# A change to a kernel

A Trainium2 kernel in raw Bass. Each change is traced through the code before it is run; then its result is given, and at the end why.

## The inputs

From the reference program:

~~~python
D_MODEL = 1024
BATCH = 1
SEQ = 512
DEPTH = 1
N_META = 16
ATTN_HEADS = 4
ATTN_HEAD_DIM = 64
ATTN_VALUE_DIM = 2 * ATTN_HEAD_DIM
ATTN_WIDTH = ATTN_HEADS * ATTN_VALUE_DIM
CONV_WIDTH = D_MODEL - ATTN_WIDTH
CONV_K = 3
MIX_WIDTH = ATTN_WIDTH + CONV_WIDTH
IN_PROJ_WIDTH = 3 * ATTN_WIDTH + 3 * CONV_WIDTH
N_EXPERTS = 16
EC_CAPACITY_FACTOR = 2
D_FF_EXPERT = 2 * D_MODEL
ROPE_THETA = 10000.0
Q_BLOCK = 128
NORM_EPS = 1e-6
DEPTH_2 = 2
CHUNK = 64
N_MEM = 256
N_A_LAYERS = DEPTH_2 // 2
N_B_LAYERS = DEPTH_2 - N_A_LAYERS
EPS = 1e-6
M_HEADS = 4
M_HEAD_DIM = D_MODEL // M_HEADS
M_WIDTH = M_HEADS * M_HEAD_DIM
CONV_W = 4
B_HEADS = 8
QK_NOPE = 128
QK_ROPE = 64
QK_HEAD = QK_NOPE + QK_ROPE
V_HEAD = 128
B_WIDTH = B_HEADS * V_HEAD
Q_LORA = 384
KV_LORA = 256
MEM_HEADS = 4
MEM_HEAD_DIM = 128
MEM_WIDTH = MEM_HEADS * MEM_HEAD_DIM
A_IN = 2 * M_WIDTH + 3 * M_WIDTH + 2 * M_HEADS + 2 * MEM_WIDTH
B_IN = Q_LORA + B_WIDTH + 2 * MEM_WIDTH
A_MIX = M_WIDTH + MEM_WIDTH
def setup_inputs(seed=0):
    out = dict(first_inputs(seed))
    for name, value in second_inputs(seed + 1).items():
        if name != "x":
            out[name + "_2"] = value
    return out
def setup_inputs(seed=0):
    import zlib
    import numpy as np
    out = dict(_drawn_inputs(seed))
    spreads = {}
    factors = {'lambda_q1': 8.0,
     'attn_subln_g': 4.578,
     'ffn_norm_g': 4.658,
     'a_norm_2': 6.581,
     'a_conv_b_2': 64.0,
     'a_ig_bias_2': 200.0,
     'a_h_norm_2': 8.0,
     'b_norm_2': 8.0,
     'b_q_lat_norm_2': 8.0,
     'b_q_gain_2': 8.0,
     'kv_norm_2': 8.0,
     'kv_lat_norm_2': 8.0,
     'k_gain_2': 8.0,
     'mem_norm_2': 8.0,
     'mem_q_gain_2': 8.0,
     'mem_k_gain_2': 8.0}
    for name, (base, spread) in spreads.items():
        noise = np.random.default_rng([zlib.crc32(name.encode()), seed]).standard_normal(out[name].shape)
        drawn = base * np.exp(spread * noise) if base else spread * noise
        out[name] = __import__('jax').numpy.asarray(drawn.astype(out[name].dtype))
    for name, factor in factors.items():
        out[name] = (out[name] * factor).astype(out[name].dtype)
    return out
~~~

## The kernel

This version passes the check below. Parts that the changes do not touch are left out, as marked.

~~~python
from contextlib import ExitStack
import numpy as np
import concourse.bass as bass
from concourse import mybir
F32 = mybir.dt.float32
F32R = mybir.dt.float32r
U32 = mybir.dt.uint32
ALU = mybir.AluOpType
ACT = mybir.ActivationFunctionType
AX = mybir.AxisListType
P = 128
D = 1024
KD = D // P
META = 16
SEQ = 512
L1 = META + SEQ
TILES1 = [(i * P, min(P, L1 - i * P)) for i in range(-(-L1 // P))]
TILES2 = [(i * P, P) for i in range(SEQ // P)]
# ... lines 19 to 21 left out
AH, AV = 4, 128
# ... lines 23 to 25 left out
FH = FF // 2
ROUNDS = -(-CAP // 8)
MEM = 256
MH, MDH = 4, 256
MW = MH * MDH
MEMH, MEMD = 4, 128
# ... lines 32 to 46 left out
def fixed_tables():
# ... lines 48 to 57 left out
    after = (i[:, None] > i[None, :])
# ... lines 59 to 68 left out
class Steps:
    def __init__(self, sem):
        self.sem, self.count = sem, 0
    def on(self, engine):
        def step(ins):
            self.count += 1
            ins.then_inc(self.sem, 1)
            engine.wait_ge(self.sem, self.count)
        return step
class Machine:
    def __init__(self, nc, ctx, dram):
        self.nc, self.ctx, self.dram = nc, ctx, dram
        self.stage, self.stage_sems, self.cooling = 0, [], []
# ... lines 82 to 85 left out
        self.ring = self.at("ring", [P, NSLOT, SLOT], self.ring_at)
        self.low_ring = self.ring_at + 6 * SLOT * 4
# ... lines 88 to 95 left out
        self.after = self.masks[:, 3 * P:4 * P]
# ... lines 97 to 104 left out
        self.gate_bias = self.keep("gate_bias", [P, 2 * MH])
        self.arena = self.keep_end
        self.dve_steps = Steps(self.lasting("dve_step"))
# ... lines 108 to 114 stand in the diff
        self.experts_sent = 0
        self.expert_loaded = [self.lasting(f"expert_loaded{i}") for i in range(NPIECE)]
    def lasting(self, name):
        return self.ctx.enter_context(self.nc.semaphore(name))
    def sem(self, name):
        s = self.nc.alloc_semaphore(name)
        self.stage_sems.append(s)
        return s
    def close(self):
        for s in self.cooling:
            self.nc.release_semaphore(s)
        for s in self.stage_sems:
            self.nc.gpsimd.sem_clear(s)
        self.cooling, self.stage_sems = self.stage_sems, []
        self.stage += 1
    def at(self, name, shape, offset, dt=F32):
# ... lines 131 to 149 left out
    def block_view(self, n):
        _, k, cols = self.blocks[n]
        flat = self.ring[:, 3 * (n % 2):3 * (n % 2) + 3, :].rearrange("p a b -> p (a b)")
        return flat[:, 0:k * cols].rearrange("p (k c) -> p k c", k=k)
    def send_blocks(self, sp, upto):
        while self.sent < min(upto, len(self.blocks)):
            n = self.sent
# ... lines 157 to 165 stand in the diff
            half = 1 if j < 8 else 0
            i = j if j < 8 else j - 12
            w = w_up if i % 2 else w_gate
            src = w[0, e, 2 * P * (i // 2):2 * P * (i // 2 + 1), half * FH:(half + 1) * FH]
        else:
            half = 0 if j < 12 else 1
            i = j - 8 if j < 12 else j - 20
            src = w_down[0, e, half * FH + 2 * P * i:half * FH + 2 * P * (i + 1), :]
        if len(src.shape) == 3:
            src = src.rearrange("o (k p) c -> p (o k) c", p=P)
        else:
            src = src.rearrange("(k p) c -> p k c", p=P)
        sp.dma_start(self.pieces[:, slot, :].rearrange("p (k c) -> p k c", k=2), src).then_inc(
# ... lines 179 to 186 left out
def wait_counted(engine, sem, value, passed):
    engine.wait_ge(sem, value)
    engine.sem_inc(passed, 1)
def spread(ap, n):
    p, k = ap.shape
    return ap.unsqueeze(2).to_broadcast([p, k, n])
class Unit:
    def __init__(self, job, u, engine, bank):
# ... lines 195 to 202 stand in the diff
        self.low = m.sem(f"{name}_low")
        self.used = m.sem(f"{name}_used")
        self.ready = m.sem(f"{name}_ready")
        self.out = {"act": m.sem(f"{name}_act_took"), "dve": m.sem(f"{name}_dve_took")}
        self.steps, self.units, self.first_unit = [], [], []
        count, n_ready, ring, last_in = {"act": 0, "dve": 0}, 0, 0, {}
        for j, job in enumerate(jobs):
            _, k, cols = self.block(j)
            n_units = self.main_units(j)
            self.first_unit.append(len(self.units))
# ... lines 213 to 219 stand in the diff
                unit.count = count[unit.engine]
                unit.before = last_in.get(unit.bank)
                last_in[unit.bank] = unit
                assert unit.before is None or unit.before.place <= s0 + self.ns - 1, name
                if unit is new[-1]:
# ... lines 225 to 233 left out
    def block(self, j):
        return self.m.blocks[self.first + j]
    def count_blocks(self):
        last = 0
# ... lines 238 to 241 left out
    def place_splits(self, slots):
        tokens = max(self.tokens(job) for job in self.jobs)
        self.w_split = [self.m.at(f"{self.name}_w{i}", [P, 2, 512], at, F32R) for i, at in enumerate(slots)]
# ... lines 245 to 252 left out
    def wait_low(self, pe, s):
        pe.wait_ge(self.low, self.low_count(s + 1))
    @staticmethod
    def tokens(job):
        return 512 if "split" in job else job["act"].shape[2]
    def main_units(self, j):
        job = self.jobs[j]
        if job["kind"] == "features":
            return -(-self.block(j)[2] // P)
        return len(job["tiles"])
    def psum(self, unit):
        bank = self.m.ps[:, unit.bank, :]
        job = self.jobs[unit.job]
        if job["kind"] == "features":
            return bank[0:min(P, self.block(unit.job)[2]), 0:self.tokens(job)]
        return bank[0:job["tiles"][unit.u][1], 0:self.block(unit.job)[2]]
# ... lines 269 to 274 stand in the diff
            if key in self.jobs[j]:
                return self.jobs[j][key](k)
        return self.a_split[s % self.ns]
    def multiply(self, pe, unit, w, a, first, last):
        job, u = self.jobs[unit.job], unit.u
        cols = self.block(unit.job)[2]
        for i, (x, y) in enumerate(((0, 0), (0, 1), (1, 0))):
            if job["kind"] == "features":
                lhs, rhs = w[:, x, u * P:min((u + 1) * P, cols)], a[:, y, 0:self.tokens(job)]
            else:
                t0, rows = job["tiles"][u]
# ... lines 286 to 312 stand in the diff
        weights = (self.m.block_view(self.first + j)[:, k, :], self.w_split[s % self.ns][:, :, 0:cols])
        if "split" in self.jobs[j]:
            return (weights,)
        tokens = self.tokens(self.jobs[j])
# ... lines 317 to 323 stand in the diff
        for wait in self.jobs[j].get("ready", {}).get(k, ()):
            act.wait_ge(*wait)
        gain = self.jobs[j].get("gain")
        for i, (x, parts) in enumerate(self.operands(s)):
            scale = self.m.col(gain, k) if gain and i == 0 else 1.0
            self.m.nc.scalar.activation(parts[:, 0, :], x, ACT.Copy, scale=scale).then_inc(self.high, 1)
    def lows(self, dve, s):
        j, k = self.steps[s]
        gain = self.jobs[j].get("gain")
        for i, (x, parts) in enumerate(self.operands(s)):
            dve.wait_ge(self.high, self.high_count(s) + i + 1)
            if gain and i == 0:
                ins = self.m.nc.vector.scalar_tensor_tensor(
                    out=parts[:, 1, :], in0=x, scalar=self.m.col(gain, k), in1=parts[:, 0, :].bitcast(F32),
                    op0=ALU.mult, op1=ALU.subtract)
            else:
                ins = self.m.nc.vector.tensor_tensor(parts[:, 1, :], x, parts[:, 0, :].bitcast(F32), ALU.subtract)
            ins.then_inc(self.low, 1)
    def take(self, engine, unit):
        engine.wait_ge(*unit.done)
        ins = self.jobs[unit.job]["take"](None, unit.u, self.psum(unit))
        if ins is None:
# ... lines 346 to 354 stand in the diff
                else:
                    self.lows(engine, s)
            for unit in self.units:
                if unit.place == s and unit.engine == which:
                    self.take(engine, unit)
            for work in (after or {}).get(s, []):
                work()
    def send(self, sp, ahead=2):
        self.m.send_blocks(sp, self.first + len(self.jobs) + ahead)
    def stage(self, ahead=2, tail=None, pe_work=None, act_work=None, dve_work=None, pool_work=None, head=None):
# ... lines 365 to 385 left out
class PairGemm(SplitGemm):
    def place_splits(self, slots):
        self.w_split = [self.m.at(f"{self.name}_w{i}", [P, 2, 256], at, F32R) for i, at in enumerate(slots)]
    @staticmethod
    def tokens(job):
        return L1
    def main_units(self, j):
        return 2 if self.jobs[j]["kind"] == "features" else -(-len(TILES1) // 2)
    def psum(self, unit):
# ... lines 395 to 397 left out
        tiles = TILES1[2 * unit.u:2 * unit.u + 2]
        return pair[0:tiles[0][1], 0:len(tiles), 0:256]
    def multiply(self, pe, unit, w, a, first, last):
        psum, u = self.psum(unit), unit.u
        for i, (x, y) in enumerate(((0, 0), (0, 1), (1, 0))):
            for b in range(psum.shape[1]):
                if self.jobs[unit.job]["kind"] == "features":
                    lhs, rhs = w[:, x, u * P:(u + 1) * P], a[:, y, b * HALF1:(b + 1) * HALF1]
                else:
                    t0, rows = TILES1[2 * u + b]
                    lhs, rhs = a[:, x, t0:t0 + rows], w[:, y, :]
                ins = pe.matmul(psum[:, b, :], lhs, rhs, start=(first and i == 0), stop=(last and i == 2))
        return ins
class FeatureGemm:
    def __init__(self, m, name, kept, takes, pair, slots):
        self.m, self.kept, self.takes = m, kept, takes
        self.ns, self.n_steps = len(slots), 2 * len(takes)
        self.psum = m.ps[:, pair:pair + 2, 0:HALF1]
        self.w_split = [m.at(f"{name}_w{i}", [P, 2, 4, P], at, F32R) for i, at in enumerate(slots)]
        self.high, self.low = m.sem(f"{name}_high"), m.sem(f"{name}_low")
        self.used, self.took = m.sem(f"{name}_used"), m.sem(f"{name}_took")
        self.units = []
        while len(self.units) < len(takes):
            self.units += [(m.taken, c) for c in range(0, m.blocks[m.taken][2], P)]
            m.block_free[m.taken] = (m.stage, self.low, 2 * len(self.units))
            m.taken += 1
    def weights(self, s):
        u, a = divmod(s, 2)
        block, c = self.units[u]
        return self.m.block_view(block)[:, 4 * a:4 * a + 4, c:c + P]
    def high_of(self, act, s):
        if s % 2 == 0 and self.units[s // 2][1] == 0:
            self.m.wait_block(act, self.units[s // 2][0])
        if s >= self.ns:
            act.wait_ge(self.used, s - self.ns + 1)
        self.m.nc.scalar.activation(self.w_split[s % self.ns][:, 0], self.weights(s), ACT.Copy).then_inc(self.high, 1)
# ... lines 434 to 437 left out
    def multiply(self, pe, s):
# ... lines 439 to 450 left out
    def take(self, dve, u):
        dve.wait_ge(self.used, 2 * u + 2)
        self.takes[u](self.psum).then_inc(self.took, 1)
# ... lines 454 to 463 left out
def first_layer_stage(m, tok, hn, qk, v, raw, turns, rot_work, kept, slots, late_slots, mixed, names, at, start_at, scales_at):
# ... lines 465 to 467 left out
    scale = 64.0 ** -0.5
    tok_junk = m.area("n1_junk", [P, D], start_at)
    stage = m.area("gain_rows", [P, 2, P], start_at + 4096)
# ... lines 471 to 484 left out
    tokens = [m.sem(f"tokens{t}_loaded") for t in range(nt)]
# ... lines 486 to 488 left out
    for name, src in names:
# ... lines 490 to 497 left out
    def take_qk(n0, scale=1.0):
# ... lines 499 to 514 left out
    jobs = [dict(kind=kind, act=hn, engine=engine, take=take, early=True) for kind, engine, take in takes]
    jobs[0]["ready"] = {0: [(n1["evicted"], 2 * nt - 1)], 4: [(n1["evicted"], 2 * nt)]}
    for j, job in enumerate(jobs):
# ... lines 518 to 527 left out
    units = [(h, t) for h in range(AH) for t in range(len(TILES1))]
# ... lines 529 to 544 left out
    with nc.Block() as block:
# ... lines 546 to 661 left out
        def _(act):
# ... lines 663 to 686 left out
            def squares():
                act.wait_ge(n1["cleared"], 1)
                nc.scalar.activation(tok_ss[:, 1, 0:1], m.eps[:], ACT.Sqrt)
                for i, t in enumerate(order):
                    n = TILES1[t][1]
                    act.wait_ge(tokens[t], came[t])
                    nc.scalar.activation(tok_junk[0:n, :], tok[0:n, t, :], ACT.Square, scale=D ** -0.5,
                                         accum_out=tok_ss[0:n, 0, t:t + 1]).then_inc(n1["squared"], 1)
                    act.wait_ge(n1["squared"], i + 1)
# ... lines 696 to 722 left out
        def _(dve):
# ... lines 724 to 743 left out
            def squares(u):
                h, t = units[u]
                n = TILES1[t][1]
                dve.wait_ge(s["o_ready"], u + 1)
                nc.vector.tensor_tensor_reduce(
                    out=junk[0:n, :], in0=o[0:n, t, h, :], in1=o[0:n, t, h, :], scale=1.0 / AV, scalar=0.0,
                    op0=ALU.mult, op1=ALU.add,
                    accum_out=ss[0:n, 0, t * AH + h:t * AH + h + 1]).then_inc(s["squared"], 1)
                dve.wait_ge(s["squared"], u + 1)
# ... lines 753 to 758 left out
            def take_tokens():
# ... lines 760 to 763 left out
                for t in order:
                    t0, n = TILES1[t]
                    for half in range(2):
                        dve.wait_ge(n1["turned"], u + 1)
                        bank = ps[:, u % 4, :].rearrange("p (k c) -> p k c", k=4)[:, :, 0:n]
# ... lines 769 to 807 left out
            nc.vector.memset(stage[:], 0.0).then_inc(n1["cleared"], 1)
# ... lines 809 to 811 left out
            after = {3: [invert], 8: [take_scales], 11: [take_gains], 18: [sum_lambda], 24: [take_lambda]}
# ... lines 813 to 836 left out
            for t, (t0, n) in enumerate(TILES1):
                dve.wait_ge(s["o_turned"], t + 1)
                bank = ps[:, t % 4, :].rearrange("p (k c) -> p k c", k=4)[:, :, 0:n]
# ... lines 840 to 842 left out
        def _(pool):
            step = m.pool_steps.on(pool)
            p = nc.gpsimd
            pool.wait_ge(tokens[order[-1]], came[order[-1]])
            for i, name in enumerate(("lambda_q1", "lambda_k1", "lambda_q2", "lambda_k2")):
                pool.dma_start(lq[:, i, :], dram[name].to_broadcast([P, 64])).then_inc(wide, 16)
            for i, src in enumerate((dram["b_q_gain_2"], dram["k_gain_2"].unsqueeze(0))):
                pool.dma_start(m.gpe[:, i, :], src[:, NOPE:].to_broadcast([P, ROPE])).then_inc(wide, 16)
# ... lines 851 to 856 left out
            def queries(u):
                h, t = units[u]
                t0, n = TILES1[t]
                if u >= 3:
                    pool.wait_ge(s["scored"], 2 * (u - 2))
                for i in range(2):
                    d = slice(64 * i, 64 * i + 64)
                    p.tensor_copy(qz[d, u % 3, i, 0:n], qk[d, h, t0:t0 + n]).then_inc(s["q_ready"], 1)
                    pool.wait_ge(s["q_ready"], 2 * u + i + 2)
            work = iter(())
            for u in range(nu):
                queries(u)
                if u in chunks:
# ... lines 870 to 873 left out
                    work = convolution(m, raw, mixed, shifted[:], c)
                for _, ins in zip(range(2), work):
# ... lines 876 to 890 stand in the diff
        self.pool_low = m.sem(f"{name}_pool_low")
        super().__init__(m, name, jobs, slots, banks=banks)
    def place_splits(self, slots):
        self.w_split = [self.m.at(f"{self.name}_w{i}", [P, 2, 512], at, F32R) for i, at in enumerate(slots)]
    def block(self, j):
        return (None, KD, 512)
# ... lines 897 to 908 left out
    def wait_low(self, pe, s):
        pe.wait_ge(*self.low_done(s))
    def high_of(self, act, s):
# ... lines 912 to 914 left out
        elif k == 0:
            self.m.wait_block(act, self.first + j)
        if s >= self.ns:
            act.wait_ge(self.used, s - self.ns + 1)
        self.m.nc.scalar.activation(self.w_split[s % self.ns][:, 0, :], self.weights(s), ACT.Copy).then_inc(self.high, 1)
# ... lines 920 to 931 left out
class MemoryKeys:
    def __init__(self, m, name, layer, rows, keys, banks, at):
        self.m, self.layer, self.rows, self.keys, self.banks = m, layer, rows, keys, banks
        self.ss = m.area(f"{name}_ss", [P, 3, 2, MEMH], at)
        self.junk = m.area(f"{name}_junk", [P, MEMD], at + 96)
        self.squared, self.root = m.sem(f"{name}_squared"), m.sem(f"{name}_root")
        self.inverse, self.scaled = m.sem(f"{name}_inverse"), m.sem(f"{name}_scaled")
        self.turned, self.ready = m.sem(f"{name}_turned"), m.sem(f"{name}_ready")
    def head(self, t, h):
# ... lines 941 to 949 left out
    def squares(self, act):
        for n in range(2 * MEMH):
            self.square(act, n)
        self.take_root(act)
# ... lines 954 to 956 left out
    def scale(self, act, first=0, count=2 * MEMH):
        act.wait_ge(self.inverse, 1)
        for n in range(first, first + count):
            t, h = n % 2, n // 2
            self.m.nc.scalar.activation(self.head(t, h), self.head(t, h), ACT.Copy,
                                        scale=self.ss[:, 2, t, h:h + 1]).then_inc(self.scaled, 1)
# ... lines 963 to 970 left out
    def take(self, act):
        act.wait_ge(self.turned, 2)
        for pair in range(2):
            self.m.nc.scalar.activation(self.keys[:, 2 * pair:2 * pair + 2, :].rearrange("p h t -> p (h t)"),
                                        self.m.ps[:, self.banks[pair], :], ACT.Copy,
                                        scale=self.m.col("mem_k", self.layer)).then_inc(self.ready, 1)
def memory_rows(m, mem_x, mem_split, at):
# ... lines 978 to 1000 left out
    def on_scalar(act):
        def squares():
            act.wait_ge(loaded, 16)
            for t in range(2):
                nc.scalar.activation(junk[:], mem_x[:, t, :], ACT.Square, scale=D ** -0.5,
                                     accum_out=ss[:, 0, t:t + 1]).then_inc(squared, 1)
                act.wait_ge(squared, t + 1)
            nc.scalar.activation(ss[:, 1, :], ss[:, 0, :], ACT.Sqrt, bias=m.eps[:, 0:1]).then_inc(root, 1)
        def scale():
            act.wait_ge(inverse, 1)
            for t in range(2):
                nc.scalar.activation(mem_x[:, t, :], mem_x[:, t, :], ACT.Copy, scale=ss[:, 2, t:t + 1]).then_inc(scaled, 1)
        def highs(pair):
            act.wait_ge(turned, pair + 1)
            for k in range(2):
                nc.scalar.activation(mem_split[:, 2 * pair + k, 0, :], ps[:, 7, k * MEM:(k + 1) * MEM], ACT.Copy,
                                     scale=m.col("mem_norm", 2 * pair + k)).then_inc(high, 1)
        work = {4: [squares], 6: [scale]}
# ... lines 1019 to 1021 left out
    def on_vector(dve):
# ... lines 1023 to 1025 left out
        def lows(pair):
            dve.wait_ge(high, 2 * pair + 2)
            for k in range(2):
                f = 2 * pair + k
                nc.vector.scalar_tensor_tensor(
                    out=mem_split[:, f, 1, :], in0=ps[:, 7, k * MEM:(k + 1) * MEM], scalar=m.col("mem_norm", f),
                    in1=mem_split[:, f, 0, :].bitcast(F32), op0=ALU.mult, op1=ALU.subtract).then_inc(low, 1)
        work = {5: [invert]}
        for pair in range(4):
            work.setdefault(FIRST + 3 + 2 * pair, []).append(lambda pair=pair: lows(pair))
        return work
    return load, on_tensor, on_scalar, on_vector
def memory_keys(m, rows, keys, at):
    k = MemoryKeys(m, "mk1", 1, rows, keys, (6, 7), at)
    on_tensor = lambda pe: {12: [lambda: k.turn(pe)]}
    on_scalar = lambda act: {2: [lambda: k.squares(act)], 9: [lambda: k.scale(act)], 16: [lambda: k.take(act)]}
    on_vector = lambda dve: {7: [lambda: k.invert(dve)]}
    return on_tensor, on_scalar, on_vector
def router_stage(m, h, w, w_loaded, mem_split, mk_rows, mv, ht, normed, small, slots, first_rows, xg):
    nc, ps = m.nc, m.ps
    nt = len(TILES1)
    last = TILES1[-1][1]
# ... lines 1048 to 1051 left out
    at = small + 416 + 4 * SETS * L1
# ... lines 1053 to 1059 left out
    sent = m.area("router_sent", [1, 4], at + 1120)
# ... lines 1061 to 1065 left out
    s = {name: m.sem("router_" + name) for name in names.split()}
    resid_stored, stored = m.sem("resid_stored"), m.sem("xhat_stored")
    def take(dst):
        def f(step, u, psum):
            if dst is mk_rows:
                nc.scalar.wait_ge(resid_stored, 16 * nt)
                nc.scalar.wait_ge(s["normed"], nt)
            return nc.scalar.activation(dst[:, u, :], psum, ACT.Copy)
        return f
    jobs = [dict(kind="tokens", act=None, split=lambda k: mem_split[:, k], tiles=TILES2[:2], engine="act", take=take(dst),
                 early=True) for dst in (mk_rows, mv)]
    g = KeptGemm(m, "mem0", jobs, slots, banks=4, dve_steps=())
    NS, n_steps = g.ns, len(g.steps)
    AHEAD = 3
    with nc.Block() as block:
# ... lines 1081 to 1091 left out
        def _(pool):
# ... lines 1093 to 1098 left out
            nc.gpsimd.memset(sent[:], 0).then_inc(s["gather_sent"], 1)
# ... lines 1100 to 1164 left out
        def _(dve):
# ... lines 1166 to 1168 left out
            for u in range(2 * nt):
# ... lines 1170 to 1172 left out
                bank = ps[:, 4 + u % 3, :].rearrange("p (k c) -> p k c", k=4)[:, :, 0:n]
# ... lines 1174 to 1225 left out
class FinalWork:
    def __init__(self, m, x, gained, r, hn, mem_split, mk_rows, mv, weights, grow, numbers, y_split, hot, row, junks, at,
                 slots, used, keys):
        self.keys = keys
        self.m, self.x, self.gained, self.r, self.hn, self.grow, self.numbers = m, x, gained, r, hn, grow, numbers
        self.y_split, self.hot, self.row, self.junks, self.used = y_split, hot, row, junks, used
# ... lines 1232 to 1236 left out
        def take(dst):
            return lambda step, u, psum: m.nc.scalar.activation(dst[:, u, :], psum, ACT.Copy)
        jobs = [dict(kind="tokens", act=None, split=lambda k: mem_split[:, k], tiles=TILES2[:2], engine="act",
                     take=take(dst), early=True) for dst in (mk_rows, mv)]
# ... lines 1241 to 1274 left out
        work = {1: [lambda: place(0), lambda: place(1)], 2: [lambda: place(2)], 4: [lambda: place(3)]}
        work[0] = [lambda: self.keys.turn(pe)]
        work[7] = [lambda: pe.wait_ge(self.keys.ready, 2)]
# ... lines 1278 to 1283 left out
        count = 0
# ... lines 1285 to 1321 left out
        for unit in g.units:
# ... lines 1323 to 1347 left out
            nc.vector.tensor_tensor(self.gained[:, t, :], self.x[:, t, :], self.grow[:], ALU.mult).then_inc(s["gained"], 1)
# ... lines 1349 to 1371 left out
def experts_stage(m, at, memory, final, rows_in, xg, mk):
    nc, ps = m.nc, m.ps
    PIECES = 24
# ... lines 1375 to 1388 left out
    used = m.sem("ex_pieces_used")
# ... lines 1390 to 1443 left out
            def products(n, e, banks, parts, k0, start, stop):
                pe.wait_ge(low_done, e * PIECES + (n + 1))
                w = [x[:, n % NSPLIT, :].rearrange("p (k c) -> p k c", k=2) for x in (m.high, m.low_part)]
                for k in range(2):
                    for a, b in ((0, 0), (0, 1), (1, 0)):
                        for c in range(2):
                            ins = pe.matmul(ps[0:CAP, banks + c, :], parts[a][:, k0 + k, :],
                                            w[b][:, k, c * 512:(c + 1) * 512],
                                            start=start and k == 0 and a == b == 0,
                                            stop=stop and k == 1 and a == 1)
                ins.then_inc(used, 1)
# ... lines 1455 to 1655 left out
def attention_stage(m, name, units, at, blocks_ahead=0):
# ... lines 1657 to 1660 left out
    scored = m.sem(f"{name}_scored")
    maxed = m.sem(f"{name}_maxed")
    exped = m.sem(f"{name}_exped")
    ready = m.sem(f"{name}_ready")
# ... lines 1665 to 1669 left out
    with nc.Block() as block:
# ... lines 1671 to 1707 left out
        def _(dve):
            step = m.dve_steps.on(dve)
            def head(u):
                w = units[u]["width"]
                dve.wait_ge(scored, u + 1)
# ... lines 1713 to 1716 left out
            def norm(u):
# ... lines 1718 to 1721 left out
                nc.vector.tensor_scalar(p, p, st[:, u % 4, 2:3], None, ALU.mult).then_inc(ready, 1)
            def take(u):
                dve.wait_ge(summed, u + 1)
                y = units[u]["y"]
                nc.vector.tensor_tensor(y, ps[:, 5 + u % 2, 0:P], y, ALU.mult).then_inc(taken, 1)
# ... lines 1727 to 1755 left out
class PackGemm(SplitGemm):
    def place_splits(self, slots):
        self.w_split = [self.m.at(f"{self.name}_w{i}", [P, 2, 256], at, F32R) for i, at in enumerate(slots)]
    @staticmethod
    def tokens(job):
# ... lines 1761 to 1763 left out
    def main_units(self, j):
        if self.jobs[j]["kind"] == "features":
            return -(-self.block(j)[2] // P)
        return -(-4 // self.per_bank(j))
    def psum(self, unit):
        bank = self.m.ps[:, unit.bank, :]
# ... lines 1770 to 1772 left out
        tiles = min(per, 4 - per * unit.u)
        return bank[:, 0:tiles * cols].rearrange("p (t c) -> p t c", t=tiles)
    def multiply(self, pe, unit, w, a, first, last):
# ... lines 1776 to 1782 left out
        for b in range(psum.shape[1]):
            t0 = (per * u + b) * P
            for i, (x, y) in enumerate(((0, 0), (0, 1), (1, 0))):
                ins = pe.matmul(psum[:, b, :], a[:, x, t0:t0 + P], w[:, y, 0:cols],
# ... lines 1787 to 1793 stand in the diff
    low = lambda name, shape, offset, dt=F32: m.at(name, shape, m.low_ring + offset, dt)
    halves = [m.at(f"hn2_split{i}", [P, 4, 2, SEQ], m.ring_at + (4 - 3 * i) * SLOT * 4, F32R) for i in range(2)]
    kept = lambda k: halves[k // 4][:, k % 4]
# ... lines 1797 to 1830 left out
    s = {name: m.sem("ml_" + name) for name in names.split()}
    def take_gates(step, u, psum):
        return nc.scalar.activation(gates[:], psum, ACT.Copy)
    def take_tokens(dst, c0):
        def f(step, u, psum):
            n, cols = psum.shape[1:]
            if dst is v:
                nc.scalar.wait_ge(s["x_ready"], 4)
# ... lines 1839 to 1853 left out
    def take_o(n0):
        def f(step, u, psum):
            n = n0 + u
            if n >= 2:
                nc.scalar.wait_ge(s["opened"], n - 1)
# ... lines 1859 to 1863 left out
        return dict(kind=kind, act=hn, engine="act", take=take, early=True, spread=1)
    jobs = [job("features", take_gates), job("tokens", take_tokens(mq, 0)), job("tokens", take_tokens(mq, 2 * P))]
    jobs += [job("features", take_silu(f0)) for f0 in (8, 10)]
    jobs += [job("features", take_qk(2 * i)) for i in range(8)]
    jobs += [job("tokens", take_tokens(v, 256 * i)) for i in range(4)]
    for i in range(4):
        jobs += [job("features", take_silu(2 * i)), job("features", take_o(2 * i))]
    MQ, MZ, QK, V, Z = 2, 3, 5, 13, 17
    for j, each in enumerate(jobs):
# ... lines 1873 to 1879 stand in the diff
        return g.units[g.first_unit[j] + u].place
    def taken(j):
        last = g.units[g.first_unit[j] + g.main_units(j) - 1]
        return g.out[last.engine], last.count
    def add(work, at, f):
        work.setdefault(at, []).append(f)
    units = [(h, t) for h in range(MH) for t in range(4)]
# ... lines 1887 to 1892 left out
    mq_at = place(MQ) + 1
    with nc.Block() as block:
# ... lines 1895 to 1904 stand in the diff
                if h == 0:
                    pe.wait_ge(s["mq_scaled"], 1)
                    pe.wait_ge(s["reach_ready"], 1)
                for t in range(4):
                    ins = pe.transpose(ps[:, 3 + h, t * P:(t + 1) * P], mq[:, t, h * P:(h + 1) * P], m.ident)
# ... lines 1910 to 1925 left out
            def decays(h):
# ... lines 1927 to 1931 left out
                if h >= 3:
                    pe.wait_ge(s["y_taken"], 2 * (h - 2))
# ... lines 1934 to 1938 left out
            def scores(u):
# ... lines 1940 to 1942 left out
                else:
                    pe.wait_ge(s["p_ready"], u)
# ... lines 1945 to 1949 left out
                ins.then_inc(s["scored"], 1)
            def turn(u):
                pe.wait_ge(s["p_ready"], u + 1)
# ... lines 1953 to 1959 left out
            def values(u):
                h, t = units[u]
                pe.wait_ge(s["pt_ready"], u + 1)
                if u == 0:
                    pe.wait_ge(s["ma_taken"], 16)
# ... lines 1965 to 1971 left out
            def turn_h(h):
                pe.wait_ge(s["scaled"], h + 1)
                pe.wait_ge(s["exped"], 4 * min(h + 3, MH))
                if h:
                    pe.wait_ge(s["y_taken"], 2 * h)
# ... lines 1977 to 1995 left out
            def answer(u):
                h = u // 4
                pe.wait_ge(s["ma_pt_ready"], u + 1)
                if u:
                    pe.wait_ge(s["ma_taken"], u)
# ... lines 2001 to 2016 left out
            for u, (h, t) in enumerate(units):
                add(work, begin(h, t), lambda u=u: scores(u))
# ... lines 2019 to 2024 stand in the diff
                act.wait_ge(s["conv_done"], n + 1)
                nc.scalar.activation(qk[:, n, :], acc[:, n % 2, :], ACT.Silu,
# ... lines 2027 to 2033 left out
            def squares_mq():
                act.wait_ge(*taken(MQ))
                act.wait_ge(g.used, 8)
# ... lines 2037 to 2057 left out
            def exps(h, j):
                act.wait_ge(s["maxed"], h + 1)
                c = j * (j + 1) // 2
                if j == 0:
                    if h >= 2:
                        act.wait_ge(s["p_ready"], 4 * (h - 1))
# ... lines 2064 to 2099 left out
                for j in range(4):
                    add(work, prepare(h) + 5 + j, lambda h=h, j=j: exps(h, j))
                add(work, begin(h, 3) + 9, lambda h=h: root(h))
# ... lines 2103 to 2109 stand in the diff
            tt, ts, stt = nc.vector.tensor_tensor, nc.vector.tensor_scalar, nc.vector.scalar_tensor_tensor
            flat = lambda x: x.rearrange("p a b -> p (a b)")
            nc.vector.memset(raw[:, :, 0:3], 0.0).then_inc(s["padded"], 1)
# ... lines 2113 to 2154 left out
            def open_gate(n):
                dve.wait_ge(s["tanh_ready"], n + 1)
                dve.wait_ge(*taken(Z + 2 * (n // 2)))
                if opened_at(n) >= finish(n // 2) + 3:
                    dve.wait_ge(s["y_taken"], n + 1)
                stt(out=y[:, n, :], in0=to[:, n % 2, :], scalar=1.0, in1=y[:, n, :], op0=ALU.add,
                    op1=ALU.mult).then_inc(s["opened"], 1)
# ... lines 2162 to 2169 left out
            def ma_take(u):
# ... lines 2171 to 2175 left out
                tt(x, ps[:, 7, 0:P], x, ALU.mult).then_inc(s["ma_taken"], 1)
# ... lines 2177 to 2203 left out
            def weigh(u):
# ... lines 2205 to 2207 left out
                dve.wait_ge(s["scored"], u + 1)
                if u >= 2:
                    dve.wait_ge(s["turned"], u - 1)
                stt(out=p[:, u % 2, 0:w], in0=ps[:, 5, 0:w], scalar=QS,
                    in1=e[:, h % 2, c:c + t + 1, :].rearrange("p i c -> p (i c)"), op0=ALU.mult, op1=ALU.mult,
                    accum_out=sums[:, h % 2, t:t + 1]).then_inc(s["p_ready"], 1)
            def squares(u):
                h, t = units[u]
                dve.wait_ge(s["h_ready"], u + 1)
                x = ht[:, h % 2, t, :]
                nc.vector.tensor_tensor_reduce(
                    out=junk[:], in0=x, in1=x, scale=1.0 / MDH, scalar=0.0, op0=ALU.mult, op1=ALU.add,
                    accum_out=ss[:, h % 2, t:t + 1]).then_inc(s["squared"], 1)
                dve.wait_ge(s["squared"], u + 1)
            def variance(h):
                d = den[:, h % 2]
                dve.wait_ge(s["p_ready"], 4 * (h + 1))
# ... lines 2225 to 2237 left out
            def take_h(h):
                for f in range(2):
                    n = 2 * h + f
                    dve.wait_ge(s["h_turned"], n + 1)
                    if opened_at(n) < finish(h) + 3:
                        dve.wait_ge(s["opened"], n + 1)
                    stt(out=y[:, n, :], in0=ps[:, 3 + f, :], scalar=m.col("a_h_norm", n), in1=y[:, n, :],
                        op0=ALU.mult, op1=ALU.mult).then_inc(s["y_taken"], 1)
# ... lines 2246 to 2265 left out
            for n in range(MW // P):
                add(work, opened_at(n), lambda n=n: open_gate(n))
            for u, (h, t) in enumerate(units):
# ... lines 2269 to 2275 stand in the diff
                nc.gpsimd.tensor_scalar(x[:, t, :], gained[:, t, :], r[:, 1, 1, t:t + 1], None,
                                        ALU.mult).then_inc(s["x_ready"], 1)
            pool.wait_ge(s["mq_inverse"], 1)
            heads = mq[:].rearrange("p t (g w) -> p t g w", g=MEMH)
            nc.gpsimd.tensor_tensor(heads, heads, ms[:, 2].unsqueeze(3).to_broadcast([P, 4, MEMH, MEMD]),
                                    ALU.mult).then_inc(s["mq_scaled"], 1)
def latent_stage(m, x, xt, kt, kpt, qt, qpt, v, y, mqt, slots):
# ... lines 2283 to 2290 left out
    mq = m.area("mq3", [P, 4, MEMH, MEMD], 65536)
# ... lines 2292 to 2307 left out
    at = 106496
# ... lines 2309 to 2343 left out
    def engine(name):
# ... lines 2345 to 2357 left out
    def take_kv(c, name):
        def f(step, u, psum):
            if u == 0 and c >= 2:
                engine(name).wait_ge(k_turned, c - 1)
# ... lines 2362 to 2374 left out
        return dict(kind=kind, act=act, tiles=TILES2, engine=name, take=take, early=True, **more)
    kv_engine = ["act", "dve", "act", "dve"]
    both = lambda n: [(r["act_took"], n), (r["dve_took"], n)]
    jobs = [job("tokens", xt, "act", take_lat, gain="kv_norm", ready={0: both(2), 4: both(4)}),
            job("tokens", xt, "act", take_ql, gain="b_norm")]
# ... lines 2380 to 2388 left out
    def taken(j):
        last = g.units[g.first_unit[j] + g.main_units(j) - 1]
        return g.out[last.engine], last.count
    def used_after(j):
        return g.used, sum(1 for i, _ in g.steps if i <= j)
    def add(work, s, f):
        work.setdefault(s, []).append(f)
# ... lines 2396 to 2712 left out
            def scale(x, r):
                return tt(x, x, r.unsqueeze(3).to_broadcast(list(x.shape)), ALU.mult)
# ... lines 2715 to 2730 left out
def two_blocks(nc, dram):
    with ExitStack() as ctx:
# ... lines 2733 to 2789 left out
        hn = m.area("hn1", [P, KD, L1], 20480)
        qk = m.area("qk1", [P, KD, L1], 20480 + feat)
        v = m.area("v1", [P, len(TILES1), AH * AV], 20480 + 2 * feat)
        at = 20480 + 2 * feat + 10240
        raw = m.area("raw1", [P, 12, L1], at)
        turns = m.area("turns1", [P, 2, L1], at + 48 * L1)
        work = at + 56 * L1
# ... lines 2797 to 2818 left out
        out_stage(m, "out1", hn, h, TILES1, spare, banks=7, beside=(*beside, last_chunk), head=load_early,
                  ready={AH + 3: [(convolved, 1)]})
        m.close()
        mk = [m.area(f"mk{l}", [P, MEMH, MEM], 16384 + 8192 * l) for l in range(2)]
        mv = [m.area(f"mv{l}", [P, 2, 512], 20480 + 8192 * l) for l in range(2)]
# ... lines 2824 to 2840 left out
        gained = m.area("fin_gained", [P, 4, D], 32768)
        roots = m.area("fin_roots", [P, 3, 2, 4], 108576)
        hn = m.low("hn2", [P, KD, SEQ], 0)
        mk_rows = m.area("mk_rows1", [P, 2, MEMH * MEMD], 24576)
        experts_stage(m, 62464, memory, (x, gained, roots, hn, mem_split, mk_rows, mv[1],
                                         [(memory[i], m.memory_loaded[i], 16) for i in range(2)], grow, numbers),
                      rows_in, xg, (mk_rows0, mk[0]))
        m.close()
        qk = m.low("qk2", [P, 16, SEQ], 16384)
        v = m.area("v2", [P, 4, MW], 32768)
# ... lines 2851 to 2862 stand in the diff
        mqt = m.area("mqt3", [P, MEMH, SEQ], 16384)
        v = m.area("v3", [P, 4, BH, NOPE], 32768)
        y = m.area("y3", [P, 12, SEQ], 49152)
# ... lines 2866 to 2869 left out
        units = memory_units(mqt, mk[1], mv[1], y)
# ... lines 2871 to 2895 left out
def kernel(**inputs):
# ... lines 2897 to 2905 left out
    for name, a in given.items():
        arrays[f"in_{name}"] = a
        dram[name] = nc.dram_tensor(f"in_{name}", a.shape, _mybir.dt.from_np(a.dtype), kind="ExternalInput").ap()
    dram["out"] = nc.dram_tensor("out_0", (1, SEQ, D), _mybir.dt.float32, kind="ExternalOutput").ap()
# ... lines 2910 to 2912 left out
~~~

## The check

Each version is built for the chip and then run in the instruction-level simulator with its race detector on. The run must end, and the outputs must be finite and agree with the reference within bounds. A version can fail by a data race, a semaphore race, a deadlock, NaN or inf, wrong values, a read of memory that it has not written, or a refusal by the build. The simulator fills memory that was never written with NaN and refuses most reads of bytes that still belong to an earlier tile.

## Change 1, to the kernel above

~~~diff
--- before.py
+++ after.py
@@ -108,7 +108,8 @@
         self.act_steps = Steps(self.lasting("act_step"))
         self.pool_steps = Steps(self.lasting("pool_step"))
         self.block_loaded = [self.lasting("block_loaded0"), self.lasting("block_loaded1")]
-        self.block_free = {}
+        self.block_free, self.first_sent = {}, {}
+        self.first_loaded = self.lasting("first_loaded")
         self.sent = 0
         self.taken = 0
         self.blocks = []
@@ -157,9 +158,16 @@
             src, k, cols = self.blocks[n]
             if n >= 2 and self.block_free[n - 2][0] == self.stage:
                 sp.wait_ge(*self.block_free[n - 2][1:])
-            sp.dma_start(self.block_view(n), src.rearrange("(k p) c -> p k c", p=P)).then_inc(
+            k0 = self.first_sent.get(n, 0)
+            sp.dma_start(self.block_view(n)[:, k0:], src[k0 * P:].rearrange("(k p) c -> p k c", p=P)).then_inc(
                 self.block_loaded[n % 2], 16)
             self.sent += 1
+    def send_first(self, sp, k0):
+        n = self.sent
+        self.first_sent[n] = k0
+        sp.wait_ge(*self.block_free[n - 2][1:])
+        sp.dma_start(self.block_view(n)[:, 0:k0], self.blocks[n][0][0:k0 * P].rearrange("(k p) c -> p k c", p=P)).then_inc(
+            self.first_loaded, 16)
     def expert_load(self, sp, j, e, slot):
         w_gate, w_up, w_down = self.dram["w_gate"], self.dram["w_up"], self.dram["w_down"]
         if j < 8 or 12 <= j < 20:
@@ -195,8 +203,10 @@
         self.job, self.u, self.engine, self.bank = job, u, engine, bank
         self.count = self.done = self.place = self.before = None
 class SplitGemm:
-    def __init__(self, m, name, jobs, slots, banks=8):
+    def __init__(self, m, name, jobs, slots, banks=8, bank_order=None, bank_waits=None):
         self.m, self.name, self.jobs, self.banks = m, name, jobs, banks
+        self.bank_waits = bank_waits or {}
+        bank_order = bank_order or range(banks)
         self.first, self.ns = m.taken, len(slots)
         self.place_splits(slots)
         self.high = m.sem(f"{name}_high")
@@ -213,7 +223,7 @@
             s0 = len(self.steps)
             self.steps += [(j, i) for i in range(k)]
             early = 2 if job.get("early") else 1
-            new = [Unit(j, u, job["engine"], (ring + u) % banks) for u in range(n_units)]
+            new = [Unit(j, u, job["engine"], bank_order[(ring + u) % banks]) for u in range(n_units)]
             ring += n_units
             for unit in new:
                 count[unit.engine] += 1
@@ -269,6 +279,9 @@
     def wait_bank(self, pe, unit):
         if unit.before is not None:
             pe.wait_ge(self.out[unit.before.engine], unit.before.count)
+            return
+        for wait in self.bank_waits.get(unit.bank, ()):
+            pe.wait_ge(*wait)
     def split_of(self, s):
         j, k = self.steps[s]
         for key in ("split", "keep"):
@@ -286,27 +299,24 @@
                 lhs, rhs = a[:, x, t0:t0 + rows], w[:, y, 0:cols]
             ins = pe.matmul(self.psum(unit), lhs, rhs, start=(first and i == 0), stop=(last and i == 2))
         return ins
-    def products(self, pe, after=None):
-        m, s = self.m, 0
-        for j, job in enumerate(self.jobs):
-            k_tiles = self.block(j)[1]
-            n_units = self.main_units(j)
-            if "split_ready" in job:
+    def products(self, pe, after=None, start=0, stop=None):
+        for s in range(start, len(self.steps) if stop is None else stop):
+            j, k = self.steps[s]
+            job, n_units, k_tiles = self.jobs[j], self.main_units(j), self.block(j)[1]
+            if k == 0 and "split_ready" in job:
                 pe.wait_ge(*job["split_ready"])
-            for k in range(k_tiles):
-                w, a = self.w_split[s % self.ns], self.split_of(s)
-                self.wait_low(pe, s)
-                for u in range(n_units):
-                    unit = self.units[self.first_unit[j] + u]
-                    if k == 0:
-                        self.wait_bank(pe, unit)
-                    ins = self.multiply(pe, unit, w, a, k == 0, k == k_tiles - 1)
-                    if k == k_tiles - 1 and u < n_units - 1:
-                        ins.then_inc(self.ready, 1)
-                ins.then_inc(self.used, 1)
-                for work in (after or {}).get(s, []):
-                    work()
-                s += 1
+            w, a = self.w_split[s % self.ns], self.split_of(s)
+            self.wait_low(pe, s)
+            for u in range(n_units):
+                unit = self.units[self.first_unit[j] + u]
+                if k == 0:
+                    self.wait_bank(pe, unit)
+                ins = self.multiply(pe, unit, w, a, k == 0, k == k_tiles - 1)
+                if k == k_tiles - 1 and u < n_units - 1:
+                    ins.then_inc(self.ready, 1)
+            ins.then_inc(self.used, 1)
+            for work in (after or {}).get(s, []):
+                work()
     def operands(self, s):
         j, k = self.steps[s]
         cols = self.block(j)[2]
@@ -317,7 +327,10 @@
         return (weights, (self.jobs[j]["act"][:, k, 0:tokens], self.split_of(s)[:, :, 0:tokens]))
     def highs(self, act, s):
         j, k = self.steps[s]
-        if k == 0:
+        k0 = self.m.first_sent.get(self.first + j, 0)
+        if k == 0 and k0:
+            act.wait_ge(self.m.first_loaded, 16)
+        if k == k0:
             self.m.wait_block(act, self.first + j)
         if s >= self.ns:
             act.wait_ge(self.used, s - self.ns + 1)
@@ -346,9 +359,9 @@
             engine.sem_inc(self.out[unit.engine], 1)
         else:
             ins.then_inc(self.out[unit.engine], 1)
-    def split(self, which, engine, after=None):
+    def split(self, which, engine, after=None, start=0):
         last = max(len(self.steps) - 1, self.units[-1].place, max(after) if after else 0)
-        for s in range(last + 1):
+        for s in range(start, last + 1):
             if s < len(self.steps):
                 if which == "act":
                     self.highs(engine, s)
@@ -876,15 +889,17 @@
                     step(ins)
             for ins in work:
                 step(ins)
-def out_stage(m, name, mixed, x, tiles, slots, ahead=2, tail=None, banks=8, beside=(None, None, None), head=None,
-              ready=None):
+def out_gemm(m, name, mixed, x, tiles, slots, ready=None, **banks):
     def take(c):
         def f(step, u, psum):
             to = x[0:tiles[u][1], u, c * 512:(c + 1) * 512]
             return m.nc.vector.tensor_tensor(to, psum, to, ALU.add)
         return f
-    SplitGemm(m, name, [dict(kind="tokens", act=mixed, tiles=tiles, engine="dve", take=take(c), ready=ready or {})
-                        for c in range(2)], slots, banks=banks).stage(ahead, tail, *beside, head=head)
+    return SplitGemm(m, name, [dict(kind="tokens", act=mixed, tiles=tiles, engine="dve", take=take(c), ready=ready or {})
+                               for c in range(2)], slots, **banks)
+def out_stage(m, name, mixed, x, tiles, slots, ahead=2, tail=None, banks=8, beside=(None, None, None), head=None,
+              ready=None):
+    out_gemm(m, name, mixed, x, tiles, slots, ready, banks=banks).stage(ahead, tail, *beside, head=head)
 class KeptGemm(SplitGemm):
     def __init__(self, m, name, jobs, slots, banks, dve_steps, weights=None):
         self.dve_steps, self.given = dve_steps, weights
@@ -1787,7 +1802,7 @@
                                 start=(first and i == 0 and b == 0),
                                 stop=(last and i == 2 and b == psum.shape[1] - 1))
         return ins
-def mixing_stage(m, hn, qk, v, y, mq, mk, mv, x, gained, r, at):
+def mixing_stage(m, hn, qk, v, y, mq, mk, mv, x, gained, r, at, out_slots, beside):
     nc, ps = m.nc, m.ps
     NQK = 2 * MW // P
     QS = MDH ** -0.5
@@ -1873,7 +1888,16 @@
         each["split" if j else "keep"] = kept
     work_at = m.arena + at - 24640
     g = PackGemm(m, "in2", jobs, [work_at + 2048 * i for i in range(4)], banks=3)
-    NS = g.ns
+    NS, END = g.ns, len(g.steps)
+    last_banks = [unit.bank for unit in g.units[-3:]]
+    bank_waits = {unit.bank: [(g.out["act"], unit.count)] for unit in g.units[-3:]}
+    bank_waits.update({3: [(s["y_taken"], 8)], 4: [(s["y_taken"], 8)], 5: [(s["p_ready"], 16)]})
+    ready = {n: [(s["opened"], n + 1), (s["y_taken"], n + 1)] for n in range(8)}
+    ready[0].append((s["scored"], 16))
+    ready[8] = [(s["ma_taken"], 16)]
+    out = out_gemm(m, "out2", y, x, TILES2, out_slots, ready, banks=6, bank_order=[5, 4, 3] + last_banks,
+                   bank_waits=bank_waits)
+    out_on_tensor, out_on_scalar, out_on_vector = beside
     def first_step(j):
         return sum(m.blocks[g.first + i][1] for i in range(j))
     def place(j, u=0):
@@ -1895,10 +1919,12 @@
         @block.sync
         def _(sp):
             g.send(sp, ahead=0)
-            sp.wait_ge(g.used, len(g.steps) - 4)
+            m.send_first(sp, 4)
+            sp.wait_ge(g.used, END - 4)
             g.send(sp, ahead=1)
-            sp.wait_ge(g.used, len(g.steps))
+            sp.wait_ge(g.used, END)
             g.send(sp, ahead=2)
+            out.send(sp)
         @block.tensor
         def _(pe):
             def turn_mq(h):
@@ -2019,6 +2045,7 @@
                 add(work, begin(h, t) + 2, lambda u=u: turn(u))
                 add(work, begin(h, t) + 4, lambda u=u: values(u))
             g.products(pe, work)
+            out.products(pe, out_on_tensor(pe))
         @block.scalar
         def _(act):
             def silu(n):
@@ -2103,7 +2130,10 @@
             for u, (h, t) in enumerate(units):
                 add(work, begin(h, t) + 5, lambda u=u: take_turned(u))
                 add(work, begin(h, t) + 7, lambda u=u: take_values(u))
+            for i in range(out.ns):
+                add(work, END + i, lambda i=i: out.highs(act, i))
             g.split("act", act, work)
+            out.split("act", act, out_on_scalar(act), out.ns)
         @block.vector
         def _(dve):
             step = m.dve_steps.on(dve)
@@ -2269,7 +2299,11 @@
                 add(work, begin(h, t) + 3, lambda u=u: weigh(u))
             for u, (h, t) in enumerate(units):
                 work.setdefault(begin(h, t) + 8, []).insert(0, lambda u=u: squares(u))
+            for i in range(out.ns):
+                add(work, END + i, lambda i=i: out.lows(dve, i))
             g.split("dve", dve, work)
+            dve.wait_ge(s["x_ready"], 4)
+            out.split("dve", dve, out_on_vector(dve), out.ns)
         @block.gpsimd
         def _(pool):
             for t in range(4):
@@ -2851,12 +2885,10 @@
         y = m.area("y2", [P, 12, SEQ], 49152)
         mq = m.area("mq2", [P, 4, MEMH * MEMD], 73728)
         work = 81920
-        mixing_stage(m, hn, qk, v, y, mq, mk[0], mv[0], x, gained, roots, work)
+        mixing_stage(m, hn, qk, v, y, mq, mk[0], mv[0], x, gained, roots, work,
+                     [m.low_ring + 16384 + 8192 * i for i in range(3)], memory_keys(m, mk_rows, mk[1], 32768))
         m.close()
         work_slots = [m.arena + 81920 + 8192 * i for i in range(3)]
-        out_stage(m, "out2", y, x, TILES2, work_slots, banks=6,
-                  beside=memory_keys(m, mk_rows, mk[1], 81920 + 24576))
-        m.close()
         xt = m.low("xt", [P, KD, SEQ], 0)
         kt = m.low("kt3", [P, BH, SEQ], 16384)
         qt = m.low("qt3", [P, BH, SEQ], 32768)
~~~

### Trace

1. The diff, hunk by hunk.
 - `Machine`: adds `first_sent` and a lasting semaphore `first_loaded`.
 - `send_blocks`/`send_first`: a block may be loaded in two parts, k-tiles 0..k0-1 on `first_loaded`, the rest on `block_loaded`.
 - `SplitGemm`: gains `bank_order` and `bank_waits`; unit banks go through `bank_order`; `wait_bank` adds waits for a bank's first user.
 - `products` and `split`: become loops over steps with `start`.
 - `highs`: waits `first_loaded` at k 0 and the block at k0.
 - `out_gemm`: split out of `out_stage`.
 - `mixing_stage`: builds `out`, with `ready` waits, banks 5, 4, 3 plus the last three of `g`, and split slots at `low_ring + 16384`.
 - sync, tensor, scalar, vector bodies: each runs `out` after `g`; the scalar and vector ones run the first `out.ns` split steps as work of `g`.
 - `two_blocks`: drops the separate `out2` stage and its close; `memory_keys` moves to area offset 32768.

2. Two-part load. `g` has 3 + 2 + 8 + 4 + 8 = 25 jobs, so after `g.send(sp, ahead=0)` the next block is n = first + 25. An `out` block has 12 k-tiles of 512 columns (y has 12): 24576 bytes, three ring slots of 8192, if a block fills its three slots. Part k0 = 4 is 4 x 512 x 4 = 8192 bytes, one slot. The kept halves sit at ring slots 4-5 (i = 0) and 1-2 (i = 1). Does the early part hit a kept half? It lands in the first slot of its group, 0 or 3, outside both. The previous occupant is block n-2, and `sp.wait_ge(*self.block_free[n - 2][1:])` covers it. The remaining part goes after `g.used` reaches END-4, as in the old order. Closed.

3. Its consumer. For `out`, j = 0: k0 = 4, so k = 0 waits `first_loaded` at 16, k = 4 calls `wait_block`. For every other job k0 = 0 and `if k == k0` is the old test. `first_sent[n]` is filled in the sync body, written ahead of the scalar body. `first_loaded` gets one DMA of 16, and full 16 means landed, as the Trainium skill's DMA page states. Closed.

4. Split slots. qk2 is `m.low` offset 16384, 16 x 512 x 4 = 32768 bytes, so 16384..49152. The three slots start at 16384, 24576 and 32768, and end by 40960 at 8192 spacing, inside qk2. Can a high overwrite a qk tile still being read? `ready[0].append((s["scored"], 16))` makes step 0 of ScalarE wait for all 16 score groups, incremented on the matmuls themselves. Later steps follow on the same queue behind that wait, and the lows wait on the highs.

5. Inputs of `out`. y tiles 0..7 wait `opened` n+1 and `y_taken` n+1; tile 8 waits `ma_taken` 16, and 9..11 follow it on the queue. That covers both VectorE factors for either order. The residual x written by GpSimd is guarded by `dve.wait_ge(s["x_ready"], 4)` ahead of the takes.

6. Banks. Eight units over six banks: order 5, 4, 3, then g's last three banks, then 5, 4 again. First users: 5 waits `p_ready` 16 (weigh has read bank 5), 4 and 3 wait `y_taken` 8, the other three wait the count of g's last ScalarE take from that bank. The two repeats have `before` set. Other users of banks 3-5 stand partly in lines left out.

7. Interlock at the seam. ScalarE at key END+i runs `out.highs(act, i)`, VectorE at END+i runs `out.lows(dve, i)`, both appended after that key's other work. `scores` of unit 15 is keyed below END, and `g.products` only serves keys below END. Highs 0..2 need only early y tiles, `scored` 16 and `first_loaded`, none of which waits on work keyed later on ScalarE. No cycle shows.

8. The second part of the split loops. `out.split("act", act, out_on_scalar(act), out.ns)` now starts at `for s in range(start, last + 1)`. `self.ns = len(slots)`, and the slots are `[m.low_ring + 16384 + 8192 * i for i in range(3)]`, so start = 3. The work dictionary is consulted as `(after or {}).get(s, [])` for s = 3, 4, ... only. Are all its keys at least 3? `memory_keys` gives, unchanged by the diff, `on_scalar = lambda act: {2: [lambda: k.squares(act)], 9: [lambda: k.scale(act)], 16: [lambda: k.take(act)]}`. Key 2 is below 3. In the old stage the loop began at 0 and ran it.

9. Could the seam work run it instead? The dictionary added to g at END+i holds only `out.highs` for i = 0, 1, 2; `out_on_scalar` is called once, in the `out.split` line. So `k.squares(act)` is never issued. It is the only printed caller path to `square` and `take_root` in mk1; nothing else in the diff increments mk1's `squared` or `root`.

10. Consequences by engine. VectorE's dictionary is `{7: [invert]}`; 7 is at least 3, so `invert` is issued. Its body is left out, but `MemoryKeys` declares a `root` semaphore beside `inverse`, and a consumer of the root taken by ScalarE is what `root` is for. With `root` staying at 0, `invert` would stand for ever. Then ScalarE at key 9 meets `act.wait_ge(self.inverse, 1)` in `scale`, which is never met, so highs 10 onward are not issued; PE stops at step 10 waiting for the lows at the latest, and the key-12 turn is not reached. The kernel cannot end. If the hidden `invert` waited on nothing, it would read an `ss` area that the squares never filled, failing in another way; either way the keys cannot come out.

11. Remaining places. PE's key 12 is reached from start 0, and VectorE's key 7 survives. Moving mk1's `ss` and `junk` to 32768 puts them over the start of v2, whose readers are the `values` matmuls; the write order there hardly matters once the squares are missing. `latent_stage` begins after a close, so its loads do not depend on the removed close.

12. Weighing. The missing squares are certain on every schedule: start 3 against key 2. The first effect is VectorE standing on a root that nobody produces, with ScalarE and PE queued behind it. No earlier race was found in the printed lines. The forecast is a hang in the merged stage.

Verdict before the run: it deadlocks (chance of passing: 3 in 100).

### Result

The version deadlocked.

~~~text
DeadlockException: Deadlock detected!
simulate(): machine quiescent with 64 timeline(s) still parked — deadlock:
  core 0 I-11073: parked on SemWait { wait: SyncWait { sync_type: semaphore, id: 127, ant_name: Some("mk1_root"), wait_mode: sem_ge_imm, wait_value: Some(1), wait_reg: None }, receive_overhead_ns: 7 }
  core 0 I-11176: parked on SemWait { wait: SyncWait { sync_type: semaphore, id: 96, ant_name: Some("barrier_Pool_Activation_PE_DVE_SP_gather"), wait_mode: sem_ge_imm, wait_value: Some(4), wait_reg: None }, receive_overhead_ns: 8 }
  core 0 I-6444: parked on SemWait { wait: SyncWait { sync_type: semaphore, id: 190, ant_name: Some("out2_low"), wait_mode: sem_ge_imm, wait_value: Some(23), wait_reg: None }, receive_overhead_ns: 0 }
[cut]
~~~

## Trying a fix

Step 8 found it, with step 10 for the wait. mk1_root parked at >= 1 is the root that the skipped key 2 never took; out2_low at 23 is likely the first block's last weight low, 2 x 11 + 1. The message is cut. Key 3 supplies the root.

~~~diff
--- before.py
+++ after.py
@@ -1054,5 +1054,5 @@
     k = MemoryKeys(m, "mk1", 1, rows, keys, (6, 7), at)
     on_tensor = lambda pe: {12: [lambda: k.turn(pe)]}
-    on_scalar = lambda act: {2: [lambda: k.squares(act)], 9: [lambda: k.scale(act)], 16: [lambda: k.take(act)]}
+    on_scalar = lambda act: {3: [lambda: k.squares(act)], 9: [lambda: k.scale(act)], 16: [lambda: k.take(act)]}
     on_vector = lambda dve: {7: [lambda: k.invert(dve)]}
     return on_tensor, on_scalar, on_vector
~~~

At key 3 the squares are issued before key 7 needs the root, and no count changes. They follow `out.highs` of step 3, which waits for `used` 1, so every `values` matmul precedes the writes of `ss` and `junk` over v2. The other keys, 7, 9, 12 and 16, are reached. The risk is a race at the seam that the hang hid: the slots over qk2, or banks 3 to 6, whose users are partly left out. Chance of passing: 80 in 100.

The patched version passed the check.

The run confirms that `squares` at key 3 lets the merged stage end with values in bounds; the patched version was not run on a chip. It cures the fault and gives up nothing of the change: the root is taken in time for `invert`, one key later than before. The reading of `out2_low` at 23 guessed at left-out lines, and the pass does not test it. No other printed key lies below its loop's start.

## Why change 1 failed

The rule comes from the code: a job keyed below the first step of the loop that dispatches it is not issued, unless another work table holds it. Before the change that loop began at 0, so `k.squares` ran ahead of `invert`. A chip would hang too, since no instruction increments that semaphore.

The trace in hindsight. The forecast was right, and steps 8 to 10 decided it. Step 10's "PE stops at step 10 waiting for the lows at the latest" is only a bound: if VectorE parks in `invert` after lows 7, PE stops at step 8. Step 10 rested on the left-out body of `invert`; the message's wait for the root bears it out. Step 11 left open the move of `ss` and `junk` over v2. In the patched version the squares come after `highs` of step 3, which waits for a `used` increment that PE makes after the `values` matmuls of `g`. Step 6's bank users in left-out lines stay untraced; the passing run, which shares them, reports no fault there.

To carry over. When a loop that dispatches work by step number is given a later start, check every key of each work table handed to it against that start, and that the skipped keys are issued elsewhere.
